# A change to a kernel

A Trainium2 kernel in raw Bass. Each change is traced through the code before it is run; then its result is given, and at the end why.

## The inputs

From the reference program:

~~~python
D_MODEL = 2048
BATCH = 1
SEQ = 256
DEPTH = 1
CHUNK = 64
EPS = 1e-6
M_HEADS = 8
M_HEAD_DIM = D_MODEL // M_HEADS
M_WIDTH = M_HEADS * M_HEAD_DIM
M_CONV = 4
A_HEADS = 8
A_QK_DIM = D_MODEL // (2 * A_HEADS * 2) * 2
A_V_DIM = 2 * A_QK_DIM
A_QK_WIDTH = A_HEADS * 2 * A_QK_DIM
A_WIDTH = A_HEADS * A_V_DIM
Q_BLOCK = 128
ALIBI_SLOPES = 2.0 ** (-8.0 * np.arange(1, A_HEADS + 1) / A_HEADS)
D_FF = 5632
FF_CONV = 3
IN_SIZES = (2 * M_WIDTH,
            M_WIDTH,
            M_WIDTH,
            2 * M_HEADS,
            A_QK_WIDTH,
            A_QK_WIDTH,
            A_WIDTH,
            2 * D_MODEL)
IN_TOTAL = int(sum(IN_SIZES))
IN_SPLITS = [int(s) for s in np.cumsum(IN_SIZES)[:-1]]
kernel_name = 'hybrid_mlstm_diffattn_convffn'
_drawn_inputs = setup_inputs
def setup_inputs(seed: int = 0) -> dict:
    key = jax.random.key(seed)
    ks = jax.random.split(key, 24)
    f32 = jnp.float32
    def nrm(k, shape, scale):
        return jax.random.normal(k, shape, f32) * scale
    def gain(k, n):
        return 1.0 + nrm(k, (DEPTH, n), 0.02)
    b_i = nrm(ks[3], (DEPTH, M_HEADS), 0.1)
    b_f = jnp.linspace(3.0, 6.0, M_HEADS, dtype=f32)[None, :] + nrm(ks[4], (DEPTH, M_HEADS), 0.1)
    return {
        'x': nrm(ks[0], (BATCH, SEQ, D_MODEL), 1.0),
        'g_pre_mix': gain(ks[1], D_MODEL),
        'w_in': nrm(ks[2], (DEPTH, D_MODEL, IN_TOTAL), D_MODEL ** -0.5),
        'b_gates': jnp.concatenate([b_i, b_f], axis=-1),
        'm_conv_w': nrm(ks[5], (DEPTH, M_CONV, 2 * M_WIDTH), M_CONV ** -0.5),
        'm_conv_b': nrm(ks[6], (DEPTH, 2 * M_WIDTH), 0.02),
        'm_head_norm': gain(ks[7], M_WIDTH),
        'lambda_q1': nrm(ks[8], (DEPTH, A_QK_DIM), 0.1),
        'lambda_k1': nrm(ks[9], (DEPTH, A_QK_DIM), 0.1),
        'lambda_q2': nrm(ks[10], (DEPTH, A_QK_DIM), 0.1),
        'lambda_k2': nrm(ks[11], (DEPTH, A_QK_DIM), 0.1),
        'a_head_norm': gain(ks[12], A_WIDTH),
        'w_branch_m': nrm(ks[13], (DEPTH, M_WIDTH, D_MODEL), M_WIDTH ** -0.5),
        'w_branch_a': nrm(ks[14], (DEPTH, A_WIDTH, D_MODEL), A_WIDTH ** -0.5),
        'w_out': nrm(ks[15], (DEPTH, D_MODEL, D_MODEL), D_MODEL ** -0.5),
        'g_post_mix': gain(ks[16], D_MODEL),
        'g_pre_ffn': gain(ks[17], D_MODEL),
        'w_up': nrm(ks[18], (DEPTH, D_MODEL, 2 * D_FF), D_MODEL ** -0.5),
        'ffn_conv_w': nrm(ks[19], (DEPTH, FF_CONV, 2 * D_FF), FF_CONV ** -0.5),
        'ffn_conv_b': nrm(ks[20], (DEPTH, 2 * D_FF), 0.02),
        'w_down': nrm(ks[21], (DEPTH, D_FF, D_MODEL), D_FF ** -0.5),
        'g_post_ffn': gain(ks[22], D_MODEL),
    }
def setup_inputs(seed=0):
    import zlib
    import numpy as np
    out = dict(_drawn_inputs(seed))
    spreads = {}
    factors = {'m_conv_b': 8.0,
     'm_head_norm': 6.09,
     'a_head_norm': 4.23,
     'g_post_mix': 3.504,
     'g_pre_ffn': 3.415,
     'ffn_conv_b': 3.428,
     'g_post_ffn': 4.887}
    for name, (base, spread) in spreads.items():
        noise = np.random.default_rng([zlib.crc32(name.encode()), seed]).standard_normal(out[name].shape)
        drawn = base * np.exp(spread * noise) if base else spread * noise
        out[name] = __import__('jax').numpy.asarray(drawn.astype(out[name].dtype))
    for name, factor in factors.items():
        out[name] = (out[name] * factor).astype(out[name].dtype)
    return out
~~~

## The kernel

This version passes the check below. Parts that the changes do not touch are left out, as marked.

~~~python
from contextlib import ExitStack
import numpy as np
import concourse.bass as bass
from concourse import mybir
F32 = mybir.dt.float32
F32R = mybir.dt.float32r
ALU = mybir.AluOpType
ACT = mybir.ActivationFunctionType
AX_X = mybir.AxisListType.X
ds = bass.ds
P = 128
T = 256
TB = T // P
D = 2048
KT = D // P
HEADS = 8
HD = D // HEADS
QKD = 128
DFF = 5632
FT = DFF // P
CHUNK = 64
V_PITCH = HD + 4
EPS = 1e-6
LAM_INIT = 0.2
SCALE_A = float(QKD) ** -0.5
M_Q, M_K, M_V, M_O = 0, D, 2 * D, 3 * D
M_IF = 4 * D
A_Q = M_IF + 2 * HEADS
A_K, A_V, G_M, G_A = A_Q + D, A_Q + 2 * D, A_Q + 3 * D, A_Q + 4 * D
RING = 4
UNIT = 1024
PITCH = UNIT + 32
LOOKAHEAD = 3
UNITS_CHUNK = KT // 2
TURNS_MIX, U_MIX = 4, 8 * UNITS_CHUNK
TURNS_BR, U_BR = 4, 3 * UNITS_CHUNK
TURNS_OUT, U_OUT = KT // 4, 8
TURNS_UP, U_UP = DFF // 512, 2 * UNITS_CHUNK
TURNS_DOWN, U_DOWN = FT // 4, 8
BASE_MIX = 0
BASE_BR = BASE_MIX + TURNS_MIX * U_MIX
BASE_OUT = BASE_BR + TURNS_BR * U_BR
BASE_UP = BASE_OUT + TURNS_OUT * U_OUT
BASE_DOWN = BASE_UP + TURNS_UP * U_UP
UNITS = BASE_DOWN + TURNS_DOWN * U_DOWN
def away(u):
    return u % RING * PITCH
def level_h(u):
    return u % RING * PITCH + (-16 if u % 2 else 16)
def level_ks(u):
    return u % RING * PITCH + (0 if u % 2 else 32)
def home_mix(u):
    return level_h(u) if u % U_MIX // UNITS_CHUNK in (2, 5) else away(u)
C_GPM, C_GMH, C_GAH, C_GPF = 0, 16, 32, 48
C_GB = 64
C_MCW, C_MCB = 65, 193
C_FCW, C_FCB = 225, 489
C_ALL = 577
C_EARLY = 65
F_ROW = 32
X_MS, X_RS, S_MS, S_RS = 0, 6, 8, 13
HALF = D // 2
PIECES = ((0, 0, HALF), (0, HALF, HALF), (1, 0, HALF), (1, HALF, HALF // 2), (1, HALF + HALF // 2, HALF // 2))
PIECES_EARLY = (0, 1, 3)
ROW_PIECES = ((0, 0, HALF), (0, HALF, HALF)) + tuple((1, c, HALF // 2) for c in range(0, D, HALF // 2))
QUARTER = D // 4
PIECES_OF = [[i for i, p in enumerate(PIECES) if p[0] == b] for b in range(TB)]
ROW_PIECES_OF = [[i for i, p in enumerate(ROW_PIECES) if p[0] == b] for b in range(TB)]
S_ID, S_ALIBI, S_TRI, S_SLOPE, S_ALL = 0, 128, 512, 640, 648
def shape_constants():
    c = np.zeros((P, S_ALL), np.float32)
    c[:, S_ID:S_ID + P] = np.eye(P)
    q = P + np.arange(P)[:, None]
    k = np.arange(T)[None, :]
    late = np.where(k // CHUNK <= q // CHUNK, -np.abs(q - k), -1e30)
    c[:, S_ALIBI:S_ALIBI + P] = late[:, P:]
    c[:, S_ALIBI + P:S_ALIBI + P + T] = late
    s, t = np.arange(P)[:, None], np.arange(P)[None, :]
    c[:, S_TRI:S_TRI + P] = np.where(s <= t, 0.0, -1e30)
    c[:, S_SLOPE:S_SLOPE + HEADS] = 2.0 ** (-8.0 * np.arange(1, HEADS + 1) / HEADS) / SCALE_A
    return c
def channel_rows(a):
    gate_bias = np.zeros((1, P), np.float32)
    gate_bias[0, 0:HEADS] = a["b_gates"][0, 0:HEADS]
    gate_bias[0, F_ROW:F_ROW + HEADS] = a["b_gates"][0, HEADS:]
    rows = [a[n].reshape(-1, P) for n in ("g_pre_mix", "m_head_norm", "a_head_norm", "g_pre_ffn")]
    rows += [gate_bias] + [a[n].reshape(-1, P) for n in ("m_conv_w", "m_conv_b", "ffn_conv_w", "ffn_conv_b")]
    gates = a["w_in"][0][:, M_IF:M_IF + 2 * HEADS].reshape(KT, P, 2 * HEADS).transpose(1, 0, 2).reshape(P, -1)
    return np.ascontiguousarray(np.concatenate([np.concatenate(rows).T, gates], axis=1))
def build_layer(nc, x, w_in, w_branch_m, w_branch_a, w_out, g_post_mix, w_up, w_down, g_post_ffn,
# ... lines 91 to 95 left out
    rows_dram = nc.dram_tensor("rows_dram", [3, HEADS, T], F32, kind="Internal").ap()
    ctx = ExitStack()
    with ctx:
        def sb(name, shape, dt=F32, stack=ctx):
            return stack.enter_context(nc.sbuf_tensor(name, shape, dt))
        def sem(name):
            return ctx.enter_context(nc.semaphore(name))
# ... lines 103 to 110 left out
        stat = sb("stat", [P, 16])
        terms = sb("terms", [P, 3, 4])
# ... lines 113 to 145 left out
        x1 = sb("x1", [P, TB, D])
# ... lines 147 to 149 left out
        xn = sb("xn", [P, TB, D])
        gate = xn[:, 0, :].rearrange("p (t c) -> p t c", c=T)
        poly = xn[:, 1, :].rearrange("p (t c) -> p t c", c=T)
        ps = ctx.enter_context(nc.psum_tensor("ps", [P, 8, 512], F32))
# ... lines 154 to 160 left out
        chan_loaded = sem("chan_loaded")
        tables_loaded = sem("tables_loaded")
        wif_loaded = sem("wif_loaded")
        lam_loaded = sem("lam_loaded")
        chan_ready = sem("chan_ready")
        x_ms = sem("x_ms")
        x_rs = sem("x_rs")
        xn_ready = sem("xn_ready")
        h_psum = sem("h_psum")
        h_hi_done = sem("h_hi_done")
        h_done = sem("h_done")
        wif_h = sem("wif_h")
        wif_ready = sem("wif_ready")
# ... lines 174 to 220 left out
        ks_done = sem("ks_done")
        gpost_loaded = sem("gpost_loaded")
        xres_loaded = sem("xres_loaded")
        piece_done = sem("piece_done")
        ms_piece = sem("ms_piece")
        gained = sem("gained")
        mix_rs = sem("mix_rs")
        x1_ready = sem("x1_ready")
        up_bias = sem("up_bias")
        gate_conv = sem("gate_conv")
        gate_sq = sem("gate_sq")
        gate_arg = sem("gate_arg")
        gate_tanh = sem("gate_tanh")
# ... lines 234 to 238 left out
        block = ctx.enter_context(nc.Block())
        def tile_bank(k, count):
            return (2, 3, 4, 5, 6, 2, 3, 4)[k // 2] if count else k // 2 % 7
        gate_a = og[:].rearrange("p t c -> p (t c)")[0:HEADS, :]
# ... lines 243 to 248 left out
        def quarter_of(tensor, b, q):
            return tensor[:, b, q * QUARTER:(q + 1) * QUARTER]
        def piece(tensor, i):
            b, c0, n = PIECES[i]
            return tensor[:, b, c0:c0 + n]
        def row_piece(tensor, i):
            b, c0, n = ROW_PIECES[i]
            return tensor[:, b, c0:c0 + n]
        def ps_piece(i):
            b, c0, n = PIECES[i]
            return ps[:, 4 * b + c0 // 512:4 * b + (c0 + n) // 512, :].rearrange("p b c -> p (b c)")
        def rows_place(u, by_halves):
            return (u % 4, u // 4) if by_halves else (u // 2, u % 2)
        def last_split(u):
            if u < RING:
                return w_hi[:, level_ks(u):level_ks(u) + UNIT], w_lo[:, level_ks(u):level_ks(u) + UNIT]
            return h_units[0][:, u % RING, :], h_units[1][:, u % RING, :]
        def next_tile(u, first, last):
            if first:
                return {5: 4, 6: 5, 7: 6}.get(u)
            if last:
                return {0: 3}.get(u)
            return u // 2 + 3 if u % 2 == 0 else None
        def units_done(n):
            return n + 1 + RING
        @block.sync
        def _(sp):
            def load(n, slot, dst_src):
                sp.wait_ge(raw_free, n + 1)
                dst, src = dst_src
                sp.dma_start(dst, src).then_inc(raw_loaded[slot], 16)
            def chunk_unit(u, view, col):
                k = 2 * (u % UNITS_CHUNK)
                return raw[:, u % RING, :].rearrange("p (k c) -> p k c", k=2), view[:, k:k + 2, ds(col, 512)]
            def rows_loads(turns, per_turn, base, view):
                for u in range(per_turn):
                    k, half = rows_place(u, True)
                    load(base + u, u % RING, (raw[:, u % RING:u % RING + 1, :],
                                              view[:, k:k + 1, half * UNIT:(half + 1) * UNIT]))
                with sp.Fori(1, turns - 1) as turn:
                    for u in range(per_turn):
                        k, half = rows_place(u, False)
                        load(turn * per_turn + (base + u), u % RING,
                             (raw[:, u % RING:u % RING + 1, :],
                              view[:, ds(turn * 4 + k, 1), half * UNIT:(half + 1) * UNIT]))
                for u in range(per_turn):
                    k, half = rows_place(u, True)
                    k += (turns - 1) * 4
                    load((turns - 1) * per_turn + base + u, u % RING,
                         (raw[:, u % RING:u % RING + 1, :], view[:, k:k + 1, half * UNIT:(half + 1) * UNIT]))
            for i in range(len(ROW_PIECES)):
                sp.dma_start(row_piece(gm_rows, i), row_piece(x_v, i)).then_inc(x_loaded[i], 16)
            sp.dma_start(v[:, 0, 0, 0:KT * 2 * HEADS], chan_rows[:, C_ALL:C_ALL + KT * 2 * HEADS]).then_inc(wif_loaded, 16)
            with sp.Fori(1, TURNS_MIX + 1) as turn:
                for c, base in enumerate((A_Q, A_K, A_V, M_Q, M_K, M_V, M_O, G_M)):
                    for i in range(UNITS_CHUNK):
                        u = c * UNITS_CHUNK + i
                        load(turn * U_MIX + (u - U_MIX), u % RING, chunk_unit(u, w_in_v, turn * 512 + (base - 512)))
            with sp.Fori(1, TURNS_BR + 1) as turn:
                for c, (view, base) in enumerate(((w_in_v, G_A), (w_bm_v, 0), (w_ba_v, 0))):
                    for i in range(UNITS_CHUNK):
                        u = c * UNITS_CHUNK + i
                        load(turn * U_BR + (BASE_BR - U_BR + u), u % RING, chunk_unit(u, view, turn * 512 + (base - 512)))
            rows_loads(TURNS_OUT, U_OUT, BASE_OUT, w_out_v)
            with sp.Fori(1, TURNS_UP + 1) as turn:
                for u in range(U_UP):
                    col = turn * 512 + ((DFF if u >= UNITS_CHUNK else 0) - 512)
                    load(turn * U_UP + (BASE_UP - U_UP + u), u % RING, chunk_unit(u, w_up_v, col))
            rows_loads(TURNS_DOWN, U_DOWN, BASE_DOWN, w_down_v)
            for i in range(len(ROW_PIECES)):
                sp.wait_ge(fin_ready, i + 1)
                sp.dma_start(row_piece(out_v, i), row_piece(xn, i)).then_inc(stored, 16)
            sp.wait_ge(stored, 16 * len(ROW_PIECES))
        @block.gpsimd
        def _(pool):
            steps = [0]
            def then(ins):
                steps[0] += 1
                ins.then_inc(pool_step, 1)
                pool.wait_ge(pool_step, steps[0])
            def root(out_ap, in_ap, eps):
                n = out_ap.shape[1]
                nc.gpsimd.tensor_tensor(out_ap, in_ap, terms[:, eps, 0:n], ALU.add)
                pool.drain()
                return nc.gpsimd.tensor_tensor(out_ap, out_ap, terms[:, 0, 0:n], ALU.pow)
            nc.gpsimd.memset(v[:, :, :, HD:HD + 1], 1.0)
            nc.gpsimd.memset(terms[:, 0, :], -0.5)
            nc.gpsimd.memset(terms[:, 1, :], EPS)
            then(nc.gpsimd.memset(terms[:, 2, :], 1e-37))
            for part in (hm_hi, hm_lo):
                ins = nc.gpsimd.memset(part[:, :, 0:P].bitcast(F32), 0.0)
            ins.then_inc(wif_zero, 1)
            def inverse_root(pieces, b, column, ready, before, out_column, done):
                first = stat[:, column + pieces[0]:column + pieces[0] + 1]
                for i in pieces[1:]:
                    pool.wait_ge(ready, before + i + 1)
                    nc.gpsimd.tensor_scalar(first, first, stat[:, column + i:column + i + 1],
                                            EPS if i == pieces[-1] else 0.0, ALU.add, ALU.add)
                    pool.drain()
                nc.gpsimd.tensor_tensor(stat[:, out_column + b:out_column + b + 1], first, terms[:, 0, 0:1],
                                        ALU.pow).then_inc(done, 1)
            for b in range(TB):
                inverse_root(ROW_PIECES_OF[b], b, X_MS, x_ms, 0, X_RS, x_rs)
            PADS = 128
            a0, a1 = gate_a[:, 0:384], gate_a[:, 384:768]
            g0, g1 = gate_g[:, 0:384], gate_g[:, 384:768]
            then(nc.gpsimd.memset(gate_a[:, 0:768], 0.0))
            then(nc.gpsimd.memset(gate_g[:, 0:768], 0.0))
            pool.wait_ge(gates_log, 1)
            then(nc.gpsimd.tensor_scalar(a0[:, PADS:], fT, 0.0, None, ALU.min))
            then(nc.gpsimd.tensor_tensor(a0[:, PADS:], a0[:, PADS:], gate_log, ALU.subtract))
            src, dst = a0, a1
            for k in (1, 2, 4, 8, 16, 32, 64, 128):
                then(nc.gpsimd.tensor_tensor(dst[:, PADS:], src[:, PADS:], src[:, PADS - k:384 - k], ALU.add))
                src, dst = dst, src
# ... lines 364 to 375 left out
            for row, val in enumerate((src[:, PADS:], iT, F)):
                pool.dma_start(rows_dram[row], val).then_inc(gate_io2, 16)
            pool.wait_ge(gate_io2, 48)
            pool.dma_start(neg_g[:].rearrange("p h t -> p (h t)"),
                           rows_dram[0].rearrange("h t -> (h t)").partition_broadcast(P)).then_inc(gates_ready, 16)
# ... lines 381 to 385 left out
            with pool.Fori(0, TURNS_MIX) as g:
                pool.wait_ge(a_ss, g + 1)
                root(ss[:, 4:8], ss[:, 0:4], 1).then_inc(a_rs, 1)
                pool.wait_ge(m_d2, g + 1)
                pool.wait_ge(m_ss, g + 1)
                den = den2[:].rearrange("p j b -> p (j b)")
                nc.gpsimd.tensor_tensor(den, den, terms[:, 1, :], ALU.mult)
                pool.drain()
                nc.gpsimd.tensor_tensor(ss[:, 8:12], ss[:, 8:12], den, ALU.add)
                pool.drain()
                root(ss[:, 12:16], ss[:, 8:12], 2).then_inc(m_rs, 1)
            for b in range(TB):
                inverse_root(PIECES_OF[b], b, S_MS, ms_piece, 0, S_RS, mix_rs)
                inverse_root(ROW_PIECES_OF[b], b, X_MS, x_ms, len(ROW_PIECES), X_RS, x_rs)
            for b in range(TB):
                inverse_root(PIECES_OF[b], b, S_MS, ms_piece, len(PIECES), S_RS, mix_rs)
        @block.scalar
        def _(scalar):
            def copy(out_ap, in_ap, scale=1.0):
                return nc.scalar.activation(out_ap, in_ap, ACT.Copy, scale=scale)
            def split(n4, n, slot, at):
                scalar.wait_ge(raw_loaded[slot], n4 * 16 + 16)
                scalar.wait_ge(pe_done, n + 1)
                copy(w_hi[:, at:at + UNIT], raw[:, slot, :]).then_inc(hi_done, 1)
            def split_ahead(turn, per_turn, base, u, home):
                u += LOOKAHEAD
                split(turn * (per_turn // RING) + (base + u) // RING, turn * per_turn + (base + u), u % RING, home(u))
            def banks(lo, n, k):
                return ps[:, lo:lo + n, :].rearrange("p b (t c) -> p (b t) c", c=k)
            def norm_tiles(count, gain, between=None, at=0):
                for k in range(KT):
                    if k == at and between:
                        between()
                    if k % 2 == 0:
                        scalar.wait_ge(h_psum, (count + k) // 2 + 1)
                    ins = copy(h_hi[:, k, :], ps[:, tile_bank(k, count), k % 2 * T:k % 2 * T + T],
                               scale=chan[:, gain + k:gain + k + 1])
                    if k % 2:
                        ins.then_inc(h_hi_done, 1)
            def squares(src, i, place, scratch, column, done):
                b, c0, n = place
                nc.scalar.activation(scratch[:, b * D + c0:b * D + c0 + n], src, ACT.Square, scale=float(D) ** -0.5,
                                     accum_out=stat[:, column + i:column + i + 1]).then_inc(done, 1)
            nc.scalar.sem_inc(read_act, 2)
            nc.scalar.sem_inc(ga_read, 1)
# ... lines 431 to 436 left out
            scalar.wait_ge(wif_zero, 1)
            copy(hm_hi[:, :, 0:HEADS], wif_raw[:, :, 0:HEADS])
            copy(hm_hi[:, :, F_ROW:F_ROW + HEADS], wif_raw[:, :, HEADS:]).then_inc(wif_h, 1)
            scalar.wait_ge(chan_loaded, 16)
            norm_tiles(0, C_GPM, lambda: split(0, 0, 0, away(0)), 10)
            split(0, 1, 1, away(1))
            scalar.dma_start(chan[:, C_EARLY:C_ALL], chan_rows[:, C_EARLY:C_ALL]).then_inc(chan_loaded, 16)
            scalar.dma_start(shp[:, S_ALIBI:S_ALL], consts[:, S_ALIBI:S_ALL]).then_inc(tables_loaded, 16)
            lams = on[:].rearrange("p a b c -> p (a b c)")
            scalar.dma_start(lams[:, 0:4 * QKD], lambdas.partition_broadcast(P)).then_inc(lam_loaded, 16)
            split(0, 2, 2, away(2))
            scalar.wait_ge(gates_psum, 1)
            nc.scalar.activation(iT, ps[0:HEADS, 7, 0:T], ACT.Identity, bias=chan[0:HEADS, C_GB:C_GB + 1])
            nc.scalar.activation(fT, ps[F_ROW:F_ROW + HEADS, 7, 0:T], ACT.Identity,
                                 bias=chan[F_ROW:F_ROW + HEADS, C_GB:C_GB + 1]).then_inc(gates_sb, 1)
            scalar.drain()
            nc.scalar.activation(gate_log, fT, ACT.Abs)
# ... lines 454 to 460 left out
            scalar.wait_ge(chan_ready, 1)
            def conv_terms(g, c, pair, dst, tiles):
                for t in tiles:
                    tile = g * 4 + (t + (KT if c == 4 else 0))
                    nc_in = ps[:, 2 * pair + t // 2, t % 2 * T:t % 2 * T + T]
                    ins = nc.scalar.activation(dst[:, t, :], nc_in, ACT.Identity, bias=chan[:, ds(tile + C_MCB, 1)],
                                               scale=chan[:, ds(tile + (C_MCW + 96), 1)])
                ins.then_inc(conv_bias, 1)
# ... lines 469 to 557 left out
            def split_last(first_unit, u):
                n = first_unit + u
                scalar.wait_ge(raw_loaded[u % RING], n // RING * 16 + 16)
                if u < RING:
                    scalar.wait_ge(pe_done, n + 1)
                copy(last_split(u)[0], raw[:, u % RING, :]).then_inc(hi_done, 1)
            def rows_phase(turns, per_turn, base, src, scale, src_ready, then_load, rest=None):
# ... lines 565 to 568 left out
                def turn(g, first, last):
                    for u in range(per_turn):
                        if not last:
                            split_ahead(g, per_turn, base, u, level_ks)
                        elif u + LOOKAHEAD < per_turn:
                            split_last(g * per_turn + base, u + LOOKAHEAD)
                        if first and u == 5:
                            scalar.wait_ge(*src_ready)
                            then_load()
                        k = next_tile(u, first, last)
                        if k:
                            copy(ks_hi[:, k % RING:k % RING + 1, :], src[:, ds(g * 4 + k, 1), :], scale=scale).then_inc(ks_h, 1)
                turn(0, True, False)
                with scalar.Fori(1, turns - 1) as g:
                    turn(g, False, False)
                turn(turns - 1, False, True)
            def load_residual():
                scalar.dma_start(x1[:], x_v).then_inc(xres_loaded, 16)
                scalar.dma_start(gpost[:, 0, :], g_post_mix[0].partition_broadcast(P)).then_inc(gpost_loaded, 16)
            scalar.wait_ge(y_ready, 2)
            rows_phase(TURNS_OUT, U_OUT, BASE_OUT, y, 0.5, (y_ready, TURNS_BR + 1), load_residual)
            act_flat = act[:].rearrange("p t c -> p (t c)")
            def output_squares(i, phase):
                if i in PIECES_EARLY:
                    scalar.wait_ge(piece_done, phase * len(PIECES_EARLY) + PIECES_EARLY.index(i) + 1)
                else:
                    last = (BASE_UP, UNITS)[phase] - 1
                    scalar.wait_ge(pe_done, units_done(last if i == len(PIECES) - 1 else last - RING))
                squares(ps_piece(i), i, PIECES[i], act_flat, S_MS, ms_piece)
            def residual_squares(i):
                scalar.wait_ge(x1_ready, i + 1)
                squares(row_piece(x1, i), i, ROW_PIECES[i], act_flat[:, TB * D:], X_MS, x_ms)
            def first_up_split(u):
                scalar.wait_ge(raw_loaded[u], BASE_UP // RING * 16 + 16)
                copy(w_hi[:, away(u):away(u) + UNIT], raw[:, u, :]).then_inc(hi_done, 1)
            output_squares(0, 0)
            output_squares(1, 0)
            residual_squares(0)
            residual_squares(1)
            output_squares(2, 0)
            first_up_split(0)
            first_up_split(1)
            output_squares(3, 0)
            output_squares(4, 0)
            first_up_split(2)
            for i in ROW_PIECES_OF[1]:
                residual_squares(i)
            norm_tiles(KT, C_GPF)
            def up_terms(g, first_tile, pair, dst):
                for t in range(4):
                    tile = g * 4 + (first_tile + t)
                    ins = nc.scalar.activation(dst[:, t, :], ps[:, 2 * pair + t // 2, t % 2 * T:t % 2 * T + T], ACT.Identity,
                                               bias=chan[:, ds(tile + C_FCB, 1)], scale=chan[:, ds(tile + (C_FCW + 176), 1)])
                    if t % 2:
                        ins.then_inc(up_bias, 1)
            def value_terms(g):
                scalar.wait_ge(pe_done, g * U_UP + units_done(BASE_UP + U_UP - 1))
                up_terms(g, FT, 1, gate[:, 4:8, :])
            def up_turn(g, first):
                for u in range(U_UP):
                    split_ahead(g, U_UP, BASE_UP, u, away)
                    if u == 0 and not first:
                        value_terms(g - 1)
                    if u == 7:
                        scalar.wait_ge(pe_done, g * U_UP + units_done(BASE_UP + u))
                        scalar.wait_ge(act_ready, g + 1)
                        up_terms(g, 0, 0, gate)
                    if u == 10:
                        scalar.wait_ge(gate_read, g * 2 + 3)
                        nc.scalar.activation(poly[:, 0:4, :], gate[:, 0:4, :], ACT.Square).then_inc(gate_sq, 1)
                    if u == 12:
                        scalar.wait_ge(gate_arg, g + 1)
                        nc.scalar.activation(poly[:, 0:4, :], poly[:, 0:4, :], ACT.Tanh,
                                             scale=(2.0 / np.pi) ** 0.5).then_inc(gate_tanh, 1)
# ... lines 643 to 645 left out
            def load_gain():
                scalar.dma_start(gpost[:, 0, :], g_post_ffn[0].partition_broadcast(P)).then_inc(gpost_loaded, 16)
# ... lines 648 to 652 left out
        def _(vec):
            def stt(out_ap, in0, scalar, in1, op0, op1):
                return nc.vector.scalar_tensor_tensor(out=out_ap, in0=in0, scalar=scalar, in1=in1, op0=op0, op1=op1)
            def split(n, slot, at):
                vec.wait_ge(hi_done, n + 1)
                nc.vector.tensor_tensor(w_lo[:, at:at + UNIT], raw[:, slot, :],
                                        w_hi[:, at:at + UNIT].bitcast(F32), ALU.subtract).then_inc(lo_done, 1)
            def split_ahead(turn, per_turn, base, u, home):
                u += LOOKAHEAD
                split(turn * per_turn + (base + u), u % RING, home(u))
            def norm_tiles(count, gain, between):
                for k in range(KT):
                    if k in between:
                        between[k]()
                    if k % 2 == 0:
                        vec.wait_ge(h_hi_done, (count + k) // 2 + 1)
                    stt(h_lo[:, k, :], ps[:, tile_bank(k, count), k % 2 * T:k % 2 * T + T], chan[:, gain + k:gain + k + 1],
                        h_hi[:, k, :].bitcast(F32), ALU.mult, ALU.subtract).then_inc(h_done, 1)
            nc.vector.sem_inc(raw_free, RING)
            for starts_at_one in (m_gated, y_ready, bm_read, ba_read, gate_read, val_read, act_ready):
                nc.vector.sem_inc(starts_at_one, 1)
            def normed(b, dst, src, count):
                vec.wait_ge(x_rs, count + b + 1)
                for q in range(4):
                    nc.vector.tensor_scalar(quarter_of(dst, b, q), quarter_of(src, b, q), stat[:, X_RS + b:X_RS + b + 1], None,
                                            ALU.mult).then_inc(xn_ready, 1)
            normed(0, gm_rows, gm_rows, 0)
            vec.wait_ge(wif_h, 1)
            for col, c0 in ((0, 0), (F_ROW, HEADS)):
                ins = nc.vector.tensor_tensor(hm_lo[:, :, col:col + HEADS], wif_raw[:, :, c0:c0 + HEADS],
                                              hm_hi[:, :, col:col + HEADS].bitcast(F32), ALU.subtract)
            ins.then_inc(wif_ready, 1)
            normed(1, gm_rows, gm_rows, 0)
            vec.wait_ge(chan_loaded, 16)
# ... lines 687 to 695 left out
            vec.drain()
            nc.vector.reduce_sum(lam[:, 0:2], lams[:, 512:768].rearrange("p (a c) -> p a c", a=2), AX_X).then_inc(lam_dots, 1)
            vec.wait_ge(lam_exp, 1)
            stt(lam[:, 2:3], lam[:, 1:2], -LAM_INIT, lam[:, 0:1], ALU.add, ALU.subtract)
# ... lines 700 to 704 left out
            flat = prob[:].rearrange("p a b -> p (a b)")
            def conv_taps(g, c, pair, dst, tiles, taps, first_tile, weight, stride):
                for j in range(1, taps):
                    for t in tiles:
                        tile = g * 4 + (first_tile + t)
                        off = t % 2 * T
                        ins = stt(dst[:, t, j:], ps[:, 2 * pair + t // 2, off:off + T - j],
                                  chan[:, ds(tile + (weight + (taps - 1 - j) * stride), 1)], dst[:, t, j:], ALU.mult, ALU.add)
                    if j < taps - 1:
                        vec.drain()
                return ins
# ... lines 716 to 805 left out
            def halves(ap):
                return ap.rearrange("p (a t) c -> p a (t c)", a=2)
            def branch_sum(g):
                vec.wait_ge(pe_done, g * U_BR + units_done(BASE_BR + U_BR - 1))
                vec.wait_ge(ga_read, g + 2)
                stt(halves(y_tmp[:]), halves(ga[:]), 1.0, ps[:, 2:4, :], ALU.add, ALU.mult).then_inc(ba_read, 1)
                vec.drain()
                nc.vector.tensor_tensor(y[:, ds(g * 4, 4), :], y[:, ds(g * 4, 4), :], y_tmp[:], ALU.add).then_inc(y_ready, 1)
            def branch_turn(g, last):
                for u in range(U_BR):
                    split_ahead(g, U_BR, BASE_BR, u, away)
                    if u == 15:
                        vec.wait_ge(pe_done, g * U_BR + units_done(BASE_BR + u))
                        vec.wait_ge(read_act, 6 * TURNS_MIX + 2)
                        stt(halves(y[:, ds(g * 4, 4), :]), halves(gm[:, ds(g * 4, 4), :]), 1.0, ps[:, 0:2, :],
                            ALU.add, ALU.mult).then_inc(bm_read, 1)
                    if u == 23 and not last:
                        branch_sum(g)
# ... lines 824 to 826 left out
            def split_last(first_unit, u):
                vec.wait_ge(hi_done, first_unit + u + 1)
                hi, lo = last_split(u)
                nc.vector.tensor_tensor(lo, raw[:, u % RING, :], hi.bitcast(F32), ALU.subtract).then_inc(lo_done, 1)
            def rows_phase(turns, per_turn, base, src, scale, tiles_before, rest, late_rest=None):
                def lo(k, slot, count):
                    vec.wait_ge(ks_h, count)
                    stt(ks_lo[:, slot:slot + 1, :], src[:, k, :], scale, ks_hi[:, slot:slot + 1, :].bitcast(F32),
                        ALU.mult, ALU.subtract).then_inc(ks_done, 1)
                for k in range(RING):
                    lo(slice(k, k + 1), k, tiles_before + k + 1)
                rest()
                def turn(g, first, last):
                    for u in range(per_turn):
                        if not last:
                            split_ahead(g, per_turn, base, u, level_ks)
                        elif u + LOOKAHEAD < per_turn:
                            split_last(g * per_turn + base, u + LOOKAHEAD)
                        if first and u == 1 and late_rest:
                            late_rest()
                        k = next_tile(u, first, last)
                        if k:
                            lo(ds(g * 4 + k, 1), k % RING, g * 4 + (tiles_before + k + 1))
# ... lines 850 to 853 left out
            rows_phase(TURNS_OUT, U_OUT, BASE_OUT, y, 0.5, 0, lambda: branch_sum(TURNS_BR - 1))
            def gain_piece(i, phase):
                b, c0, n = PIECES[i]
                vec.wait_ge(ms_piece, phase * len(PIECES) + i + 1)
                nc.vector.tensor_tensor(piece(xn, i), ps_piece(i), gpost[:, 0, c0:c0 + n], ALU.mult).then_inc(gained, 1)
            def residual(b, phase, dst, done):
                vec.drain()
                vec.wait_ge(mix_rs, TB * phase + b + 1)
                for i in ROW_PIECES_OF[b]:
                    stt(row_piece(dst, i), row_piece(xn, i), stat[:, S_RS + b:S_RS + b + 1], row_piece(x1, i),
                        ALU.mult, ALU.add).then_inc(done, 1)
            vec.wait_ge(gpost_loaded, 16)
            vec.wait_ge(xres_loaded, 16)
            gain_piece(0, 0)
            gain_piece(1, 0)
            residual(0, 0, x1, x1_ready)
            gain_piece(2, 0)
            split(BASE_UP, 0, away(0))
            gain_piece(3, 0)
            normed(0, xn, x1, TB)
            gain_piece(4, 0)
            residual(1, 0, x1, x1_ready)
            split(BASE_UP + 1, 1, away(1))
            normed(1, xn, x1, TB)
            norm_tiles(KT, C_GPF, {6: lambda: split(BASE_UP + 2, 2, away(2))})
            def value_head(g):
                vec.wait_ge(up_bias, g * 4 + 3)
                conv_taps(g, 1, 1, gate[:, 4:8, :], (0, 1), 3, FT, C_FCW, 88)
            def value_tail(g):
                vec.wait_ge(up_bias, g * 4 + 4)
                conv_taps(g, 1, 1, gate[:, 4:8, :], (2, 3), 3, FT, C_FCW, 88).then_inc(val_read, 1)
                vec.drain()
                stt(act[:, ds(g * 4, 4), :], gate[:, 0:4, :], 0.5, gate[:, 4:8, :], ALU.mult, ALU.mult).then_inc(act_ready, 1)
            def up_turn(g, first):
                for u in range(U_UP):
                    split_ahead(g, U_UP, BASE_UP, u, away)
                    if u == 0 and not first:
                        value_head(g - 1)
                    if u == 2 and not first:
                        value_tail(g - 1)
                    if u in (7, 9):
                        i = (u - 7) // 2
                        vec.wait_ge(up_bias, g * 4 + (i + 1))
                        conv_taps(g, 0, 0, gate, (2 * i, 2 * i + 1), 3, 0, C_FCW, 88).then_inc(gate_read, 1)
                    if u == 11:
                        vec.wait_ge(gate_sq, g + 1)
                        nc.vector.tensor_scalar(poly[:, 0:4, :], poly[:, 0:4, :], 0.044715, 1.0, ALU.mult, ALU.add)
                        vec.drain()
                        nc.vector.tensor_tensor(poly[:, 0:4, :], poly[:, 0:4, :], gate[:, 0:4, :], ALU.mult).then_inc(gate_arg, 1)
                    if u == 13:
                        vec.wait_ge(gate_tanh, g + 1)
                        stt(gate[:, 0:4, :], poly[:, 0:4, :], 1.0, gate[:, 0:4, :], ALU.add, ALU.mult)
            up_turn(0, True)
            with vec.Fori(1, TURNS_UP) as g:
                up_turn(g, False)
            rows_phase(TURNS_DOWN, U_DOWN, BASE_DOWN, act, 1.0, KT, lambda: value_head(TURNS_UP - 1),
                       lambda: value_tail(TURNS_UP - 1))
            vec.wait_ge(gpost_loaded, 32)
            for b in range(TB):
                for i in PIECES_OF[b]:
                    gain_piece(i, 1)
                residual(b, 1, xn, fin_ready)
        @block.tensor
        def _(pe):
            def three(out_ap, stat_hi, stat_lo, mov_hi, mov_lo, start, stop):
                nc.tensor.matmul(out_ap, stat_hi, mov_hi, start=start, stop=False, skip_group_check=True)
                nc.tensor.matmul(out_ap, stat_hi, mov_lo, start=False, stop=False, skip_group_check=True)
                return nc.tensor.matmul(out_ap, stat_lo, mov_hi, start=False, stop=stop, skip_group_check=True)
            def ready(n):
                pe.wait_ge(lo_done, n + 1 + RING)
            def unit_channels(u, pair, a_hi_t, a_lo_t):
                for kk in range(2):
                    k = 2 * (u % UNITS_CHUNK) + kk
                    for t in range(4):
                        c = away(u) + kk * 512 + t * P
                        last = three(ps[:, 2 * pair + t // 2, t % 2 * T:t % 2 * T + T],
                                     w_hi[:, c:c + P], w_lo[:, c:c + P], a_hi_t[:, k, :], a_lo_t[:, k, :],
                                     start=k == 0 and t % 2 == 0, stop=k == KT - 1)
                last.then_inc(pe_done, 1)
            def unit_tokens(u, pair):
                for kk in range(2):
                    k = 2 * (u % UNITS_CHUNK) + kk
                    c = level_h(u) + kk * 512
                    for b in range(TB):
                        last = three(ps[:, 2 * pair + b, :], h_hi[:, k, b * P:(b + 1) * P], h_lo[:, k, b * P:(b + 1) * P],
                                     w_hi[:, c:c + 512], w_lo[:, c:c + 512],
                                     start=k == 0, stop=k == KT - 1)
                last.then_inc(pe_done, 1)
            EARLY = (14, 10)
            def tile(src, count, k, b):
                if k % 4 == 0:
                    pe.wait_ge(xn_ready, count // KT * 8 + 4 * b + k // 4 + 1)
                ins = nc.tensor.transpose(ps[:, tile_bank(k, count), k % 2 * T + b * P:k % 2 * T + (b + 1) * P],
                                          src[:, b, k * P:(k + 1) * P], ident)
                if b and k % 2:
                    ins.then_inc(h_psum, 1)
            def early_tiles(src, count):
                early = EARLY[count // KT]
                for k in range(early):
                    if count and k in (4, 8):
                        pe.wait_ge(gained, 3 if k == 4 else 4)
                    tile(src, count, k, 0)
                for k in range(early):
                    tile(src, count, k, 1)
            def late_tiles(src, count, k):
                pe.wait_ge(h_done, count + k - EARLY[count // KT] + 2)
                for kk in (k, k + 1):
                    tile(src, count, kk, 0)
                    tile(src, count, kk, 1)
            def head_values(weights, j, place):
                for b, parts in ((0, ((0, 0),)), (1, ((1, 0), (2, 1)))):
                    for i, (part, s) in enumerate(parts):
                        out_ap = place(b)
                        last = nc.tensor.matmul(out_ap, weights[:, part * P:(part + 1) * P],
                                                v[:, s, j, 0:out_ap.shape[1]], start=i == 0, stop=i == len(parts) - 1)
                return last
            def heads_out():
                for t in range(4):
                    for b in range(TB):
                        last = nc.tensor.transpose(ps[:, 4 + t // 2, t % 2 * T + b * P:t % 2 * T + (b + 1) * P],
                                                   on[:, b, t // 2, t % 2 * P:(t % 2 + 1) * P], ident)
                return last
# ... lines 976 to 1076 left out
                def waits(g, u, first, last=False):
                    k, half = rows_place(u, first or last)
                    if first and k == 0:
                        bank_waits(half)
                    if half == 0:
                        pe.wait_ge(ks_done, g * 4 + (tiles_before + k + 1))
                    ready(g * per_turn + (base + u))
                def turn(g, first):
                    for u in range(per_turn):
                        waits(g, u, first)
                        for b in range(TB):
                            ins = rows_unit(u, b, first, False)
                        ins.then_inc(pe_done, 1)
# ... lines 1090 to 1102 left out
            def out_banks(half):
                if half == 0:
                    pe.wait_ge(ga_read, TURNS_BR + 1)
                    pe.wait_ge(bm_read, TURNS_BR + 1)
                    pe.wait_ge(m_on, TURNS_MIX)
                else:
                    pe.wait_ge(ba_read, TURNS_BR + 1)
            rows_phase(TURNS_OUT, U_OUT, BASE_OUT, 0, out_banks)
            early_tiles(xn, KT)
            def up_turn(g, first):
                for u in range(U_UP):
                    if u == 0:
                        pe.wait_ge(gate_read, g * 2 + 1)
                    if u == 8:
                        pe.wait_ge(val_read, g + 1)
                    if first and u < UNITS_CHUNK:
                        pe.wait_ge(h_done, KT + 2 * u + 2)
                    ready(g * U_UP + (BASE_UP + u))
                    unit_channels(u, u // UNITS_CHUNK, h_hi, h_lo)
                    if first and u < 3:
                        late_tiles(xn, KT, EARLY[1] + 2 * u)
            up_turn(0, True)
            with pe.Fori(1, TURNS_UP) as g:
                up_turn(g, False)
            def down_banks(half):
                pe.wait_ge(*((gate_read, 2 * TURNS_UP + 1) if half == 0 else (val_read, TURNS_UP + 1)))
            rows_phase(TURNS_DOWN, U_DOWN, BASE_DOWN, KT, down_banks)
_INS = ['x', 'w_in', 'w_branch_m', 'w_branch_a', 'w_out', 'g_post_mix', 'w_up', 'w_down', 'g_post_ffn']
def kernel(**inputs):
# ... lines 1132 to 1140 left out
    for name, a in laid.items():
        arrays[f"in_{name}"] = a
        args.append(nc.dram_tensor(f"in_{name}", a.shape, mybir.dt.from_np(a.dtype), kind="ExternalInput").ap())
    args.append(nc.dram_tensor("out", (1, T, D), F32, kind="ExternalOutput").ap())
# ... lines 1145 to 1148 left out
~~~

## The check

Each version is built for the chip and then run in the instruction-level simulator with its race detector on. The run must end, and the outputs must be finite and agree with the reference within bounds. A version can fail by a data race, a semaphore race, a deadlock, NaN or inf, wrong values, a read of memory that it has not written, or a refusal by the build. The simulator fills memory that was never written with NaN and refuses most reads of bytes that still belong to an earlier tile.

## Change 1, to the kernel above

~~~diff
--- before.py
+++ after.py
@@ -164,6 +164,7 @@
         lam_loaded = sem("lam_loaded")
         chan_ready = sem("chan_ready")
         x_ms = sem("x_ms")
+        x_sum = sem("x_sum")
         x_rs = sem("x_rs")
         xn_ready = sem("xn_ready")
         h_psum = sem("h_psum")
@@ -224,6 +225,7 @@
         piece_done = sem("piece_done")
         ms_piece = sem("ms_piece")
         gained = sem("gained")
+        mix_sum = sem("mix_sum")
         mix_rs = sem("mix_rs")
         x1_ready = sem("x1_ready")
         up_bias = sem("up_bias")
@@ -338,22 +340,17 @@
             for part in (hm_hi, hm_lo):
                 ins = nc.gpsimd.memset(part[:, :, 0:P].bitcast(F32), 0.0)
             ins.then_inc(wif_zero, 1)
-            def inverse_root(pieces, b, column, ready, before, out_column, done):
-                first = stat[:, column + pieces[0]:column + pieces[0] + 1]
-                for i in pieces[1:]:
-                    pool.wait_ge(ready, before + i + 1)
-                    nc.gpsimd.tensor_scalar(first, first, stat[:, column + i:column + i + 1],
-                                            EPS if i == pieces[-1] else 0.0, ALU.add, ALU.add)
-                    pool.drain()
-                nc.gpsimd.tensor_tensor(stat[:, out_column + b:out_column + b + 1], first, terms[:, 0, 0:1],
-                                        ALU.pow).then_inc(done, 1)
-            for b in range(TB):
-                inverse_root(ROW_PIECES_OF[b], b, X_MS, x_ms, 0, X_RS, x_rs)
             PADS = 128
             a0, a1 = gate_a[:, 0:384], gate_a[:, 384:768]
             g0, g1 = gate_g[:, 0:384], gate_g[:, 384:768]
             then(nc.gpsimd.memset(gate_a[:, 0:768], 0.0))
             then(nc.gpsimd.memset(gate_g[:, 0:768], 0.0))
+            def inverse_root(b, column, ready, count, out_column, done):
+                pool.wait_ge(ready, count)
+                nc.gpsimd.tensor_tensor(stat[:, out_column + b:out_column + b + 1], stat[:, column:column + 1],
+                                        terms[:, 0, 0:1], ALU.pow).then_inc(done, 1)
+            for b in range(TB):
+                inverse_root(b, X_MS + ROW_PIECES_OF[b][0], x_sum, b + 1, X_RS, x_rs)
             pool.wait_ge(gates_log, 1)
             then(nc.gpsimd.tensor_scalar(a0[:, PADS:], fT, 0.0, None, ALU.min))
             then(nc.gpsimd.tensor_tensor(a0[:, PADS:], a0[:, PADS:], gate_log, ALU.subtract))
@@ -395,10 +392,10 @@
                 pool.drain()
                 root(ss[:, 12:16], ss[:, 8:12], 2).then_inc(m_rs, 1)
             for b in range(TB):
-                inverse_root(PIECES_OF[b], b, S_MS, ms_piece, 0, S_RS, mix_rs)
-                inverse_root(ROW_PIECES_OF[b], b, X_MS, x_ms, len(ROW_PIECES), X_RS, x_rs)
+                inverse_root(b, S_MS + PIECES_OF[b][0], mix_sum, b + 1, S_RS, mix_rs)
+                inverse_root(b, X_MS + ROW_PIECES_OF[b][0], x_sum, TB + b + 1, X_RS, x_rs)
             for b in range(TB):
-                inverse_root(PIECES_OF[b], b, S_MS, ms_piece, len(PIECES), S_RS, mix_rs)
+                inverse_root(b, S_MS + PIECES_OF[b][0], mix_sum, TB + b + 1, S_RS, mix_rs)
         @block.scalar
         def _(scalar):
             def copy(out_ap, in_ap, scale=1.0):
@@ -420,8 +417,7 @@
                         scalar.wait_ge(h_psum, (count + k) // 2 + 1)
                     ins = copy(h_hi[:, k, :], ps[:, tile_bank(k, count), k % 2 * T:k % 2 * T + T],
                                scale=chan[:, gain + k:gain + k + 1])
-                    if k % 2:
-                        ins.then_inc(h_hi_done, 1)
+                    ins.then_inc(h_hi_done, 1)
             def squares(src, i, place, scratch, column, done):
                 b, c0, n = place
                 nc.scalar.activation(scratch[:, b * D + c0:b * D + c0 + n], src, ACT.Square, scale=float(D) ** -0.5,
@@ -440,11 +436,11 @@
             scalar.wait_ge(chan_loaded, 16)
             norm_tiles(0, C_GPM, lambda: split(0, 0, 0, away(0)), 10)
             split(0, 1, 1, away(1))
+            split(0, 2, 2, away(2))
             scalar.dma_start(chan[:, C_EARLY:C_ALL], chan_rows[:, C_EARLY:C_ALL]).then_inc(chan_loaded, 16)
             scalar.dma_start(shp[:, S_ALIBI:S_ALL], consts[:, S_ALIBI:S_ALL]).then_inc(tables_loaded, 16)
             lams = on[:].rearrange("p a b c -> p (a b c)")
             scalar.dma_start(lams[:, 0:4 * QKD], lambdas.partition_broadcast(P)).then_inc(lam_loaded, 16)
-            split(0, 2, 2, away(2))
             scalar.wait_ge(gates_psum, 1)
             nc.scalar.activation(iT, ps[0:HEADS, 7, 0:T], ACT.Identity, bias=chan[0:HEADS, C_GB:C_GB + 1])
             nc.scalar.activation(fT, ps[F_ROW:F_ROW + HEADS, 7, 0:T], ACT.Identity,
@@ -605,15 +601,15 @@
             output_squares(1, 0)
             residual_squares(0)
             residual_squares(1)
+            first_up_split(0)
             output_squares(2, 0)
-            first_up_split(0)
             first_up_split(1)
             output_squares(3, 0)
             output_squares(4, 0)
             first_up_split(2)
             for i in ROW_PIECES_OF[1]:
                 residual_squares(i)
-            norm_tiles(KT, C_GPF)
+            norm_tiles(KT, C_GPF, lambda: first_up_split(3), 10)
             def up_terms(g, first_tile, pair, dst):
                 for t in range(4):
                     tile = g * 4 + (first_tile + t)
@@ -626,7 +622,8 @@
                 up_terms(g, FT, 1, gate[:, 4:8, :])
             def up_turn(g, first):
                 for u in range(U_UP):
-                    split_ahead(g, U_UP, BASE_UP, u, away)
+                    if u or not first:
+                        split_ahead(g, U_UP, BASE_UP, u, away)
                     if u == 0 and not first:
                         value_terms(g - 1)
                     if u == 7:
@@ -664,19 +661,29 @@
                 for k in range(KT):
                     if k in between:
                         between[k]()
-                    if k % 2 == 0:
-                        vec.wait_ge(h_hi_done, (count + k) // 2 + 1)
+                    vec.wait_ge(h_hi_done, count + k + 1)
                     stt(h_lo[:, k, :], ps[:, tile_bank(k, count), k % 2 * T:k % 2 * T + T], chan[:, gain + k:gain + k + 1],
                         h_hi[:, k, :].bitcast(F32), ALU.mult, ALU.subtract).then_inc(h_done, 1)
             nc.vector.sem_inc(raw_free, RING)
             for starts_at_one in (m_gated, y_ready, bm_read, ba_read, gate_read, val_read, act_ready):
                 nc.vector.sem_inc(starts_at_one, 1)
+            def mean_square(pieces, column, ready, before, done):
+                first = stat[:, column + pieces[0]:column + pieces[0] + 1]
+                for i in pieces[1:-1]:
+                    vec.wait_ge(ready, before + i + 1)
+                    nc.vector.tensor_scalar(first, first, stat[:, column + i:column + i + 1], None, ALU.add)
+                    vec.drain()
+                i = pieces[-1]
+                vec.wait_ge(ready, before + i + 1)
+                nc.vector.tensor_scalar(first, first, stat[:, column + i:column + i + 1], EPS, ALU.add, ALU.add).then_inc(done, 1)
             def normed(b, dst, src, count):
                 vec.wait_ge(x_rs, count + b + 1)
                 for q in range(4):
                     nc.vector.tensor_scalar(quarter_of(dst, b, q), quarter_of(src, b, q), stat[:, X_RS + b:X_RS + b + 1], None,
                                             ALU.mult).then_inc(xn_ready, 1)
+            mean_square(ROW_PIECES_OF[0], X_MS, x_ms, 0, x_sum)
             normed(0, gm_rows, gm_rows, 0)
+            mean_square(ROW_PIECES_OF[1], X_MS, x_ms, 0, x_sum)
             vec.wait_ge(wif_h, 1)
             for col, c0 in ((0, 0), (F_ROW, HEADS)):
                 ins = nc.vector.tensor_tensor(hm_lo[:, :, col:col + HEADS], wif_raw[:, :, c0:c0 + HEADS],
@@ -866,16 +873,19 @@
             vec.wait_ge(xres_loaded, 16)
             gain_piece(0, 0)
             gain_piece(1, 0)
+            mean_square(PIECES_OF[0], S_MS, ms_piece, 0, mix_sum)
             residual(0, 0, x1, x1_ready)
+            split(BASE_UP, 0, away(0))
             gain_piece(2, 0)
-            split(BASE_UP, 0, away(0))
+            mean_square(ROW_PIECES_OF[0], X_MS, x_ms, len(ROW_PIECES), x_sum)
+            normed(0, xn, x1, TB)
             gain_piece(3, 0)
-            normed(0, xn, x1, TB)
+            mean_square(PIECES_OF[1], S_MS, ms_piece, 0, mix_sum)
             gain_piece(4, 0)
             residual(1, 0, x1, x1_ready)
-            split(BASE_UP + 1, 1, away(1))
+            mean_square(ROW_PIECES_OF[1], X_MS, x_ms, len(ROW_PIECES), x_sum)
             normed(1, xn, x1, TB)
-            norm_tiles(KT, C_GPF, {6: lambda: split(BASE_UP + 2, 2, away(2))})
+            norm_tiles(KT, C_GPF, {at: (lambda u=u: split(BASE_UP + u, u, away(u))) for u, at in ((1, 4), (2, 6), (3, 10))})
             def value_head(g):
                 vec.wait_ge(up_bias, g * 4 + 3)
                 conv_taps(g, 1, 1, gate[:, 4:8, :], (0, 1), 3, FT, C_FCW, 88)
@@ -886,7 +896,8 @@
                 stt(act[:, ds(g * 4, 4), :], gate[:, 0:4, :], 0.5, gate[:, 4:8, :], ALU.mult, ALU.mult).then_inc(act_ready, 1)
             def up_turn(g, first):
                 for u in range(U_UP):
-                    split_ahead(g, U_UP, BASE_UP, u, away)
+                    if u or not first:
+                        split_ahead(g, U_UP, BASE_UP, u, away)
                     if u == 0 and not first:
                         value_head(g - 1)
                     if u == 2 and not first:
@@ -910,8 +921,10 @@
                        lambda: value_tail(TURNS_UP - 1))
             vec.wait_ge(gpost_loaded, 32)
             for b in range(TB):
-                for i in PIECES_OF[b]:
+                for i in PIECES_OF[b][:-1]:
                     gain_piece(i, 1)
+                mean_square(PIECES_OF[b], S_MS, ms_piece, len(PIECES), mix_sum)
+                gain_piece(PIECES_OF[b][-1], 1)
                 residual(b, 1, xn, fin_ready)
         @block.tensor
         def _(pe):
@@ -1117,10 +1130,13 @@
                         pe.wait_ge(val_read, g + 1)
                     if first and u < UNITS_CHUNK:
                         pe.wait_ge(h_done, KT + 2 * u + 2)
+                    if first and u == 0:
+                        late_tiles(xn, KT, 10)
+                    if first and u == 1:
+                        late_tiles(xn, KT, 12)
+                        late_tiles(xn, KT, 14)
                     ready(g * U_UP + (BASE_UP + u))
                     unit_channels(u, u // UNITS_CHUNK, h_hi, h_lo)
-                    if first and u < 3:
-                        late_tiles(xn, KT, EARLY[1] + 2 * u)
             up_turn(0, True)
             with pe.Fori(1, TURNS_UP) as g:
                 up_turn(g, False)
~~~

### Trace

1. Hunks in order.
 - Semaphores `x_sum` and `mix_sum` are added.
 - Pool: `inverse_root` loses its sums and becomes one `pow`. It is moved behind the memsets of `gate_a` and `gate_g`.
 - Pool tail: the calls wait on `mix_sum` and `x_sum`.
 - Scalar `norm_tiles`: `h_hi_done` goes up on every tile, no longer on odd k only.
 - Scalar start: `split(0, 2, 2, away(2))` goes ahead of three DMAs.
 - Scalar residual part: `first_up_split(0)` goes ahead of `output_squares(2, 0)`; `first_up_split(3)` is new at k = 10; `split_ahead` at u = 0 of the first up turn is dropped.
 - Vector: `norm_tiles` waits `count + k + 1`. `mean_square` is new, on `stat`. Splits of units 1 to 3 run at k = 4, 6, 10, and the first `split_ahead` is dropped. The final loop is rearranged.
 - PE: late tiles 10, 12, 14 move ahead of units 0 and 1.

2. Sums, counts. `ROW_PIECES_OF` is [0,1] and [2,3,4,5]; `PIECES_OF` is [0,1] and [2,3,4]. For x, b=0, the loop `pieces[1:-1]` is empty; the last step waits `x_ms` >= 2 and computes stat[0]+stat[1]+EPS, `x_sum` 1. For b=1 it waits 4, 5, 6, with a `vec.drain()` between dependent adds, `x_sum` 2. The second round has before = 6: waits 8, then 10, 11, 12, `x_sum` 3 and 4, which are the pool's `TB + b + 1`. `mix_sum` reaches 1, 2 in phase 0 and 3, 4 in phase 1, matching too. The columns are 0..5, 6..7, 8..12, 13..14 of 16. EPS is added once. The first column needs no own wait, since ScalarE is a strict FIFO and the later count covers it.

3. Is the add legal on Vector? Input and `[P,1]` scalar are fp32 in SBUF from partition 0, EPS is an immediate. Legal. The pool `pow` reads the sum after `mean_square(...).then_inc(done, 1)`, so dropping the drain loses nothing.

4. Waits removed with the pool block: the memsets of `gate_a` (a view of `og`) and `gate_g` formerly followed pool waits on `x_ms` up to 6. Could the initial squares use those bytes as scratch? The initial `squares` calls and the definition of `gate_g` are left out, so this stays undecided.

5. Scalar start: `split(0, 2, ...)` waits `raw_loaded[2]` >= 16 and `pe_done` >= 3. The load needs `raw_free` >= 3, and `sem_inc(raw_free, RING)` gives 4. None of the three DMAs feeds that load, so moving the split closes no visible cycle.

6. `first_up_split(0)` writes w_hi[0:1024] with no `pe_done` wait. The old place stood behind `output_squares(2, 0)`, which waits unit BASE_UP-5 = 379. What covers it now? In the last turn of the out phase, `last_split` puts units 376..379 in w_hi at `level_ks` and 380..383 in `h_units`. Slot 0 holds unit 376 at [32,1056). Before the write stands `output_squares(1, 0)`, waiting `piece_done` >= 2; piece 1 is b=0, columns 1024..2047, and `rows_place(u, True)` puts half 1 in units 380..383. The emission of `piece_done` is in the left-out part of `rows_phase`, but the data of piece 1 needs unit 383. The Trainium skill's TensorE page says matmuls complete in program order, so unit 376 is finished. Vector's w_lo write follows through `hi_done` >= 385. This suspicion closes.

7. Residual order on Vector. `residual(0)` gives `x1_ready` 2; scalar does residual squares 0 and 1 (`x_ms` 8), then `first_up_split(0)`; Vector splits 384, gains piece 2 on `ms_piece` 3, sums x, and `normed(0)` waits `x_rs` 3, which the pool raises second in its tail. Then gain 3 on `ms_piece` 4, the sum on 5, gain 4, `residual(1)` on `mix_rs` 2. Scalar's squares 2, 3, 4 wait only for PE. No cycle. `residual` still starts with `vec.drain()` after the gains.

8. Unit 387: `first_up_split(3)` waits `raw_loaded[3]` >= 384//4*16+16 = 1552, the number for unit 387. Both engines skip `split_ahead` at u = 0 of the first turn only, so `hi_done` and `lo_done` are raised once for it. Slot 3 was last read by unit 379, already waited for. The lambda binds `u=u`, so each split keeps its own unit. In the final phase, gain 4 comes after a sum that needs `ms_piece` 10; in phase 0 those squares do not wait on `gained`, though the final scalar lines are left out.

9. PE: early tiles 0..9 fill banks 2,3,4,5,6. Tile pair 10,11 goes to bank 2 with `h_done` >= 18, pair 12 to bank 3 with 20, pair 14 to bank 4 with 22: exactly the old occupants read by Vector. Vector reaches k = 5 after splitting unit 385, whose hi half is ready before scalar's norm. Scalar reaches k = 9 on `h_psum` 13 and then needs 14 from late tile 11, which waits only for k = 0,1. No deadlock. Units 0 and 1 write banks 0 and 1.

10. `h_hi_done` in the norm. Scalar k = 0 copies `ps[:, tile_bank(0, 0), 0:256]`, bank 0, and raises the count to 1. Scalar k = 1 has no wait (`if k % 2 == 0` only) and reads bank 0, columns 256..511. Vector k = 0 waits `h_hi_done` >= 1 and reads bank 0, columns 0..255. What keeps Vector k = 0 apart from scalar k = 1? Before, the count rose only after k = 1, so scalar had left the bank. Now no printed wait does.

11. Are two reads harmless? The Trainium skill's PSUM page says no: ScalarE and VectorE reading one bank and quadrant together collide, even on disjoint columns, and colliding reads return wrong data. Here both take all 128 partitions.

12. Does it recur? First norm: k = 2 and 3 share bank 1, and so on to k = 14, 15. Second norm: k = 0 and 1 share bank 2, with waits 17 and 18; a middle pair 6, 7 shares bank 5; the last pair 14, 15 shares bank 4. Each even tile opens the overlap. Vector may lag in some pairs, for instance behind the split at k = 4, but at k = 8 or 12 nothing orders the two. `up_terms` signals on `t % 2`, that is per bank, so other printed handovers keep the separation that this one drops.

13. Weighing. The counts of `x_sum`, `mix_sum`, `hi_done` and the late tiles hold, and the early w_hi write is covered. The remaining fault is the unordered pair of accesses to one PSUM bank from two engines, first met in the first `norm_tiles`. The values may be right in simulation, and a detector that ignores read pairs would let it through. The forecast is a bank conflict reported as a race.

Verdict before the run: it fails with a data race (chance of passing: 20 in 100).

### Result

The version failed with a data race.

~~~text
PsumBankConflict: PSUM bank conflict (core 0): DVE READ(ps) and the earlier Activation READ(ps) both use PSUM bank 0, partitions 0-31, and nothing orders them: the earlier instruction is Activation instruction #12 and engine DVE is only synchronized with Activation instructions through #11.
Prior Instruction I-1293 : ACT Activation out=[dt.float32r@h_set+256:[[8208, 128], [1, 256]]] in=[dt.float32@ps_set+256:[[4096, 128], [1, 256]], 0, dt.float32@chan_set+1:[[577, 128], [1, 1]], 0] func=ActivationFunctionType.Copy  update:S[h_hi_done]++1
Current Instruction I-2951 : DVE TensorScalarPtr wait:S[h_hi_done]>=1 out=[dt.float32r@h_set+4096:[[8208, 128], [1, 256]]] in=[dt.float32@ps_set:[[4096, 128], [1, 256]], dt.float32@chan_set:[[577, 128], [1, 1]], dt.float32@h_set:[[8208, 128], [1, 256]]] op0=AluOpType.mult reverse0=False op1=AluOpType.subtract reverse1=False apply_transpose=False is_tensor_scalar_addr=False is_scalar_tensor_tensor=True is_tensor_tensor_scan=False negate_second_output=False  update:S[h_done]++1
~~~

## Trying a fix

Step 10 found it. Activation #12 is scalar's copy at k = 1, reading `ps_set+256` in bank 0; DVE's k = 0 read waits only `h_hi_done` >= 1, hence Activation #11. Step 12's later pairs share the slip. Both sides of the handover must return to one count per bank.

~~~diff
--- before.py
+++ after.py
@@ -418,5 +418,6 @@
                     ins = copy(h_hi[:, k, :], ps[:, tile_bank(k, count), k % 2 * T:k % 2 * T + T],
                                scale=chan[:, gain + k:gain + k + 1])
-                    ins.then_inc(h_hi_done, 1)
+                    if k % 2:
+                        ins.then_inc(h_hi_done, 1)
             def squares(src, i, place, scratch, column, done):
                 b, c0, n = place
@@ -662,5 +663,6 @@
                     if k in between:
                         between[k]()
-                    vec.wait_ge(h_hi_done, count + k + 1)
+                    if k % 2 == 0:
+                        vec.wait_ge(h_hi_done, (count + k) // 2 + 1)
                     stt(h_lo[:, k, :], ps[:, tile_bank(k, count), k % 2 * T:k % 2 * T + T], chan[:, gain + k:gain + k + 1],
                         h_hi[:, k, :].bitcast(F32), ALU.mult, ALU.subtract).then_inc(h_done, 1)
~~~

Scalar signals after both reads of a bank, and Vector waits 1 to 8, then 9 to 16, before its even tiles, so every pair is ordered in both norms. Late tiles 10, 12 and 14 need only Vector k = 1, 3 and 5, so the coarser handover closes no cycle. A later fault in the rearranged residual part or in left-out lines may still appear; the printed counts and the early w_hi write argue against it. Chance of passing: 87 in 100.

The patched version failed with a data race.

~~~text
RaceCondition: Single-core race (core 0)
WRITE(w_hi) without proper synchronization with prior op READ(w_hi) which is PE instruction #8301, but this WRITE is only synchronized with PE instructions through #8296.
Prior Instruction I-11508 :  PE Matmult out=[dt.float32@ps_set+2048:[[4096, 128], [1, 512]]] in=[dt.float32r@w_hi_set+32:[[4224, 128], [1, 512]], dt.float32r@ks_lo_set+128:[[1024, 128], [1, 128]]] start_tensor_calc=False stop_tensor_calc=False tile_size=(128, 128) tile_position=(0, 0) 
Current Instruction I-2403 : ACT Activation wait:S[raw_loaded0]>=1552 out=[dt.float32r@w_hi_set:[[4224, 128], [1, 1024]]] in=[dt.float32@raw_set:[[4096, 128], [1, 1024]], 0, 1, 0] func=ActivationFunctionType.Copy  update:S[hi_done]++1
~~~

### A second try, on top of the first

The bank conflict is gone, so the first cause stood; a fault it hid now shows. PE #8301 reads `w_hi` from 32 with `ks_lo` columns 128 on, into offset 2048, bank 4: unit 376's pass for token block b = 1. Scalar's `raw_loaded0` >= 1552 write is `first_up_split(0)`, over 0 to 1023. Change 1 put it before `output_squares(2, 0)`, leaving `piece_done` >= 2 as the nearest wait, which reaches only #8296. Likely the left-out last turn runs b = 0 for all units before b = 1. Step 6 took piece 1 for the end of unit 376. The write needs a wait for the second pass; `output_squares(2, 0)` waits `pe_done` for unit 379, so the split returns behind it. The later splits of slots 1 to 3 already stand there.

~~~diff
--- before.py
+++ after.py
@@ -603,6 +603,6 @@
             residual_squares(0)
             residual_squares(1)
+            output_squares(2, 0)
             first_up_split(0)
-            output_squares(2, 0)
             first_up_split(1)
             output_squares(3, 0)
~~~

The order of the passing kernel puts unit 379's `pe_done` before the write, so unit 376 has been read for both token blocks. Vector's earlier split of unit 384 waits `hi_done`, and `output_squares(2, 0)` needs only PE, so no cycle arises; its `w_lo` write is covered through scalar. The counts do not move. Later code of the residual part and the up turns has not yet been exercised, which leaves some risk. Chance of passing: 88 in 100.

The patched version passed the check.

The pass confirms both repairs: the bank handover and the return of `first_up_split(0)` cure their faults. It was not run on a chip. Given up are the per-tile `h_hi_done` overlap and the earlier split of unit 384. The first forecast's "the early w_hi write argue against it" was wrong: that write raced. The first try's "must return to one count per bank" was too strict: with one increment per tile, a Vector wait for `count + k + 2` before each even tile would order the same pairs. The b-outer order of the last turn is a guess at left-out lines. The moved pool block was not tested alone.

## Why change 1 failed

The first rule is in the Trainium skill's PSUM page: two engines that access one bank and quadrant at the same time collide, reads against reads and disjoint columns included. Before the change, ScalarE raised `h_hi_done` only after its second tile of a bank, so VectorE entered when both reads were over.

The second rule: a count that shows some of a unit's readers done does not free its buffer. `piece_done` >= 2 tells that piece 1, token block b = 0, is complete. Unit 376's weights are read for b = 1 as well, and those matmuls can come later in PE's order. TensorE's program order covers only what was issued before the increment. Before the change, the split of unit 384 stood behind `output_squares(2, 0)`, whose `pe_done` wait for unit 379 covered both token blocks.

On a chip, reads that overlap in time give `PSUM_COLLISION`, status 1004, and mostly wrong data; an early write of `w_hi` could feed unit 384's weights to the b = 1 products of unit 376.

The trace in hindsight. The forecast was right, by the fault that the first run reported. Steps 10 and 11 decided it: the increment after k = 0, scalar k = 1 without a wait, and the read-against-read rule. It missed a second fault. Step 6 was wrong to close its suspicion: piece 1 needs unit 383 for b = 0, but that does not put unit 376's b = 1 matmuls before the `piece_done` increment. Step 13 repeated it with "the early w_hi write is covered". The counts hold: `x_ms` 2, 6, 8, 12; `x_sum` 1 to 4; `mix_sum` 1 to 4; 1552 for unit 387; `h_done` 18, 20, 22. Step 12's second-norm repeats fit the code, but no run reached them unpatched. Step 4 rested on left-out lines; the patched version keeps the moved pool block and passed, so the check found no race there.

To carry over. When a semaphore between two engines that access PSUM is made finer, from once per bank to once per tile, check whether the first engine's next access is still in the same bank and quadrant; disjoint columns and read-only accesses do not excuse it. When a buffer is overwritten earlier, find its last reader in program order: a finished output piece does not show that every output using the same weights is finished.
